# A change to a kernel

A Trainium2 kernel in raw Bass. Each change is traced through the code before it is run; then its result is given, and at the end why.

## The inputs

From the reference program:

~~~python
D_MODEL = 1024
BATCH = 1
SEQ = 256
DEPTH = 2
N_MIXERS = 2
N_HEADS = 16
HEAD_DIM = D_MODEL // N_HEADS
Q_BLOCK = 128
CONV_WIDTH = 3
D_FF = 4 * D_MODEL
PLE_DIM = 256
N_ATTN = (DEPTH + 1) // 2
N_CONV = DEPTH // 2
RMS_EPS = 1e-6
NEG_INF = -1e30
CHUNK = 64
N_A_LAYERS = DEPTH // 2
N_B_LAYERS = DEPTH - N_A_LAYERS
RWKV_HEAD = 64
RWKV_HEADS = D_MODEL // RWKV_HEAD
DECAY_LORA = 64
A_LORA = 64
GATE_LORA = 160
LNX_EPS = 64e-5
DA_HEAD_DIM = 64
DA_HEADS = D_MODEL // (2 * DA_HEAD_DIM)
DA_V_DIM = 2 * DA_HEAD_DIM
ROPE_DIM = DA_HEAD_DIM // 4
ROPE_THETA = 500000.0
SUBLN_EPS = 1e-5
D_FF_2 = ((8 * D_MODEL + 3 * 256 - 1) // (3 * 256)) * 256
NORM_EPS = 1e-6
_drawn_inputs = setup_inputs
def setup_inputs(seed=0):
    out = dict(first_inputs(seed))
    for name, value in second_inputs(seed + 1).items():
        if name != "x":
            out[name + "_2"] = value
    return out
def setup_inputs(seed=0):
    import zlib
    import numpy as np
    out = dict(_drawn_inputs(seed))
    spreads = {}
    factors = {'g_mix_2': 6.025,
     'g_ffn_2': 40.462,
     'rw_w1_2': 24.266,
     'rw_w2_2': 23.449,
     'rw_a0_2': 6.699,
     'rw_k_k_2': 123.078,
     'rw_k_a_2': 4.032,
     'rw_lnx_w_2': 200.0,
     'rw_lnx_b_2': 200.0,
     'kv_g_2': 200.0,
     'k_norm_g_2': 200.0,
     'da_q_norm_g_2': 200.0,
     'da_lam_q1_2': 4.24,
     'da_lam_k1_2': 3.249,
     'da_lam_q2_2': 46.01,
     'da_lam_k2_2': 8.0,
     'da_subln_g_2': 200.0,
     'rw_w0_2': 3.651}
    for name, (base, spread) in spreads.items():
        noise = np.random.default_rng([zlib.crc32(name.encode()), seed]).standard_normal(out[name].shape)
        drawn = base * np.exp(spread * noise) if base else spread * noise
        out[name] = __import__('jax').numpy.asarray(drawn.astype(out[name].dtype))
    for name, factor in factors.items():
        out[name] = (out[name] * factor).astype(out[name].dtype)
    return out
~~~

## The kernel

This version passes the check below. Parts that the changes do not touch are left out, as marked.

~~~python
import concourse.bass as bass
from concourse import mybir
import math
import numpy as np
F32 = mybir.dt.float32
F32R = mybir.dt.float32r
ALU = mybir.AluOpType
ACT = mybir.ActivationFunctionType
AX = mybir.AxisListType
D = 1024
S = 256
NH = 16
NCHUNK_LOG = 5
NEG = -1.0e30
EM05 = 0.6065306597126334
LAM_INIT = 0.8 - 0.6 * math.exp(-0.3)
C_ID2 = 0
C_M1 = 256
C_LV = 512
C_SUI = 1152
C_BD = 1408
C_CM = 1536
C_DM = 1664
C_TRI = 1792
C_ONE = 1920
C_COS = 2048
C_SIN = 2064
C_N = 2080
# ... lines 29 to 53 left out
class Eng:
    def __init__(self, sem):
        self.sem, self.n, self.ops, self.seen = sem, 0, [], {}
    def wait(self, *toks):
        for t in toks:
            if t is None:
                continue
            if isinstance(t, list):
                self.wait(*t)
                continue
            sem, val = t
            if self.seen.get(sem.name, 0) < val:
                self.seen[sem.name] = val
                self.ops.append(lambda e, sem=sem, val=val: e.wait_ge(sem, val))
    def go(self, fn, *toks):
        self.wait(*toks)
        self.ops.append(fn)
    def do(self, fn, *toks):
        self.wait(*toks)
        self.n += 1
        self.ops.append(lambda e: fn(e).then_inc(self.sem, 1))
        return (self.sem, self.n)
    def play(self, e):
        for f in self.ops:
            f(e)
NSPLIT, NSTAGE, NPAR = 5, 5, 3
LOOK = NSPLIT - 1
# ... lines 81 to 88 left out
    pe, ve, ac, po, sp = ctx["engines"]
# ... lines 90 to 92 left out
        def _(e):
            sp.play(e)
        @block.gpsimd
        def _(e):
            po.play(e)
        @block.scalar
        def _(e):
            ac.play(e)
        @block.vector
        def _(e):
            ve.play(e)
        @block.tensor
        def _(e):
            pe.play(e)
def emit(nc, A, out, ctx, stop=None, dbg=None):
    off = [nc.sbuf_base() if callable(nc.sbuf_base) else nc.sbuf_base]
    off[0] = (off[0] + 63) // 64 * 64
    end = nc.sbuf_usable_end() if callable(nc.sbuf_usable_end) else nc.sbuf_usable_end
    def at(name, where, shape, dt=F32):
        return nc.alloc_sbuf_tensor_at(name, shape, dt, offset=where)
    def place(nbytes):
        o = off[0]
        off[0] += (nbytes + 31) // 32 * 32
        assert off[0] <= end, (off[0], end)
        return o
    def sb(name, shape, dt=F32):
        n = 4
        for x in shape[1:]:
            n *= x
        return at(name, place(n), shape, dt)
    sem_n = [0]
    def sem(name):
        sem_n[0] += 1
        return nc.alloc_semaphore(name)
    PS = nc.alloc_psum_tensor("PS", [128, 4096], F32)
    def bank(b, lo=0, hi=512, p0=0, p1=128):
        return PS[p0:p1, b * 512 + lo:b * 512 + hi]
    pe, ve, ac, po, sp = (Eng(sem(f"s_{x}")) for x in ("pe", "ve", "ac", "po", "sp"))
    ctx["engines"] = (pe, ve, ac, po, sp)
    SH = [sb(f"SH{i}", [128, 1024], F32R) for i in range(NSPLIT)]
    SL = [sb(f"SL{i}", [128, 1024], F32R) for i in range(NSPLIT)]
    ST = [sb(f"ST{i}", [128, 1024]) for i in range(NSTAGE)]
    PR = [sb(f"PR{i}", [128, 1024]) for i in range(NPAR)]
    CC = sb("CC", [128, C_N])
    IDR = sb("IDR", [128, 128], F32R)
    CMR = sb("CMR", [128, 128], F32R)
    DMR = sb("DMR", [128, 128], F32R)
    X = sb("X", [128, 2, D])
    SM = sb("SM", [128, 736])
    SBT = sb("SBT", [128, S])
    DG = sb("DG", [128, 2, 128])
    ASZ = 8256
    arena = place(14 * ASZ)
    def ar(name, slot, shape, dt=F32, extra=0):
        return at(name, arena + slot * ASZ + extra, shape, dt)
    XS = [(ar(f"XH{i}", 2 * i, [128, 8, S], F32R), ar(f"XL{i}", 2 * i + 1, [128, 8, S], F32R)) for i in range(2)]
    ID = CC[:, 0:128]
    def small(lo, n=1):
        return SM[:, lo:lo + n]
    s_stage = [sem(f"s_st{i}") for i in range(NSTAGE)]
    s_par = [sem(f"s_pr{i}") for i in range(NPAR)]
    s_misc = [0]
    def dma_once(dst, src, *toks, eng=None):
        s_misc[0] += 1
        s = sem(f"s_m{s_misc[0]}")
        (eng or sp).go(lambda e: e.dma_start(dst, src).then_inc(s, 16), *toks)
        return (s, 16)
    gains = []
    units = []
    params = []
    def u(src, cols=1024, p0=0, p1=128, gain=None):
        units.append(([(p0, p1, cols, src)], p0, p1, cols))
        gains.append(gain)
    def rows(w, kb, c0, c1):
        return w[kb * 128:(kb + 1) * 128, c0:c1]
# ... lines 168 to 174 left out
    def mlp_units(i):
        def down(g):
            for k in range(8):
                u(rows(A["w_mlp_down"][i], g * 8 + k, 0, 1024))
        for g in range(4):
            for k in range(8):
                u(rows(A["w_mlp_up"][i], k, g * 1024, g * 1024 + 1024), gain=8 + 24 * i + k)
            if g:
                down(g - 1)
        down(3)
    def ple_units(i):
        for k in range(2):
            u(rows(A["w_ple_proj"][i], k, 0, 1024))
        for k in range(8):
            u(rows(A["w_ple_gate"][i], k, 0, 1024), gain=16 + 24 * i + k)
    FG = [512] * 5 + [256]
# ... lines 191 to 242 left out
    def prow(src, n=1024):
        params.append((src, n))
# ... lines 245 to 257 left out
    def par_load():
        i = par_at[0]
        if i >= len(params):
            return
        par_at[0] += 1
        src, n = params[i]
        sp.go(lambda e: e.dma_start(PR[i % NPAR][:, 0:n], src.partition_broadcast(128)).then_inc(s_par[i % NPAR], 16),
              par_free.get(i - NPAR))
    def param():
        i = par_at[1]
        par_at[1] += 1
        assert i < par_at[0]
        return PR[i % NPAR], (s_par[i % NPAR], 16 * (i // NPAR + 1)), i
    def par_done(i, *toks):
        par_free[i] = list(toks)
        if par_at[0] == i + NPAR:
            par_load()
# ... lines 275 to 281 left out
        parts, p0, p1, cols = units[i]
        t, s = ST[i % NSTAGE], s_stage[i % NSTAGE]
        sp.wait(split_tok.get(i - NSTAGE))
        base = stage_cnt.get(i % NSTAGE, 0)
# ... lines 286 to 311 left out
        _, p0, p1, cols = units[i]
# ... lines 313 to 330 left out
    def take_group(n):
        i = n_used[0]
        n_used[0] += n
        while n_split[0] <= min(i + LOOK, len(units) - 1):
            unit_split()
        assert n_split[0] >= i + n
        return [(j, SH[j % NSPLIT], SL[j % NSPLIT]) for j in range(i, i + n)]
    def take():
        r = take_group(1)[0]
        pe.wait(split_tok[r[0]])
        return r
    def mm(o, l, r, start, stop, skip=True):
        pe.go(lambda e: e.matmul(o, l, r, start=start, stop=stop, skip_group_check=skip))
    def mm_t(o, l, r, start, stop, skip=True):
        return pe.do(lambda e: e.matmul(o, l, r, start=start, stop=stop, skip_group_check=skip))
    def mm3(o, l, r, start, stop):
        mm(o, l[0], r[0], start, False)
        mm(o, l[0], r[1], False, False)
        return mm_t(o, l[1], r[0], False, stop)
    def tr(o, i):
        pe.go(lambda e: e.transpose(o, i, ID))
    def tr_t(o, i):
        return pe.do(lambda e: e.transpose(o, i, ID))
    def kind_a(xs, kbs, banks, first=True, last=True, xt=None, end=False):
        tok = [None, None]
        kbs = list(kbs)
        groups = [[k] for k in kbs]
        if xt is not None and len(kbs) >= 3:
            groups = [kbs[0:3]] + [[k] for k in kbs[3:]]
        if end:
            cut = sum(len(g) for g in groups) - 3
            groups = [g for g in groups if g[-1] < kbs[0] + cut] + [kbs[cut:]]
        assert sum(len(g) for g in groups) == len(kbs)
        for g in groups:
            us = take_group(len(g))
            for m in range(2):
                if xt is not None and g is groups[0]:
                    pe.wait(xt[m])
                for k, (i, h, l) in zip(g, us):
                    pe.wait(split_tok[i])
                    for n in range(2):
                        ls = [x[:, k, m * 128:(m + 1) * 128] for x in xs]
                        rs = [x[:, n * 512:(n + 1) * 512] for x in (h, l)]
                        tok[m] = mm3(bank(banks[2 * m + n]), ls, rs, first and k == kbs[0], last and k == kbs[-1])
            for i, _, _ in us:
                pe_done[i] = tok[1]
        return tok
    def kind_b(xs, kbs, banks, nblk=8):
        for k in kbs:
            i, h, l = take()
            for f in range(nblk):
                o = bank(banks[f // 2], (f % 2) * 256, (f % 2) * 256 + 256)
                ls = [x[:, f * 128:(f + 1) * 128] for x in (h, l)]
                rs = [x[:, k, :] for x in xs]
                tok = mm3(o, ls, rs, k == kbs[0] and f % 2 == 0, k == kbs[-1] and f % 2 == 1)
            pe_done[i] = tok
        return tok
    t_cc = dma_once(CC[:, :], A["consts"])
    GT = small(656, 80)
    t_gt = dma_once(GT, A["gains"])
    t_x = dma_once(X[:, :, :], A["x"][0].rearrange("(m p) d -> p m d", p=128))
    BFO = small(600, 16)
# ... lines 393 to 398 left out
    MH = small(639)
    t_mh = ve.do(lambda e: e.memset(MH, -0.5))
    MHW = small(560, 32)
    t_mhw = ve.do(lambda e: e.memset(MHW, -0.5))
    pe.wait(t_cc, t_idr, t_cmr, t_dmr)
    ve.wait(t_cc)
    po.wait(t_cc, t_mh, t_mhw)
    bfree = {b: None for b in range(8)}
    xfree = [None, None]
    JK = ar("JK", 4, [128, 2, D])
    jk_free = [None]
    xtok = [t_x, t_x]
    def rstd(dst, src, n, eps, *toks):
        w = dst.shape[-1]
        a = ve.do(lambda e: e.tensor_scalar(dst, src, 1.0 / n, eps, ALU.mult, ALU.add), *toks)
        return po.do(lambda e: e.tensor_tensor(dst, dst, MHW[:, 0:w], ALU.pow), a)
    def squares(src, m, dst, *toks):
        return ac.do(lambda e: e.activation(JK[:, m, :], src, ACT.Square, accum_out=dst), *toks, jk_free[0])
    def transpose_split(src, stok, m, banks, xs, outf=None, *toks):
        st = stok if isinstance(stok, tuple) and isinstance(stok[0], list) else (stok, stok)
        cs = slice(m * 128, m * 128 + 128)
        r = []
        for n in range(2):
            pe.wait(bfree[banks[n]], st[n])
            for b in range(4):
                t = tr_t(bank(banks[n], b * 128, b * 128 + 128), src[:, n * 512 + b * 128:n * 512 + b * 128 + 128])
            if outf is None:
                ps = bank(banks[n]).rearrange("p (b t) -> p b t", b=4)
                bs = slice(4 * n, 4 * n + 4)
                h = ac.do(lambda e, ps=ps, bs=bs: e.activation(xs[0][:, bs, cs], ps, ACT.Copy), t, *toks)
                l = ve.do(lambda e, ps=ps, bs=bs: e.tensor_tensor(xs[1][:, bs, cs], ps, xs[0][:, bs, cs].bitcast(F32), ALU.subtract), h, *toks)
                bfree[banks[n]] = l
                r += [h, l]
        if outf is not None:
            ps = PS[:, banks[0] * 512:banks[0] * 512 + 1024].rearrange("p (b t) -> p b t", b=8)
            assert banks[1] == banks[0] + 1
            r = outf(m, ps, t)
            bfree[banks[0]] = bfree[banks[1]] = r
        return r
    XN = ar("XN", 5, [128, 2, D])
    xn_free = [None, None]
    RT_ = small(500, 2)
    xparts = [None, None]
    def norm_t(p, xs_i, base, outf=None):
        r = []
        st = [rstd(small(500 + m), small(500 + m), D, 1e-6, squares(X[:, m, :], m, small(500 + m), xtok[m])) for m in range(2)]
        c = []
        for m in range(2):
            ss = small(500 + m)
            if p is None:
                c.append(ve.do(lambda e, m=m, ss=ss: e.tensor_scalar(XN[:, m, :], X[:, m, :], ss, None, ALU.mult), st[m], xn_free[m]))
            else:
                c.append(ve.do(lambda e, m=m, ss=ss: e.scalar_tensor_tensor(XN[:, m, :], X[:, m, :], ss, p[0][:, :], ALU.mult, ALU.mult),
                               st[m], p[1], xn_free[m]))
        if p is not None:
            par_done(p[2], c[1])
        for m in range(2):
            q = transpose_split(XN[:, m, :], c[m], m, (base + 2 * m, base + 2 * m + 1), XS[xs_i] if outf is None else None,
                                outf, xfree[xs_i])
            xn_free[m] = q
            r.append(q)
        pe.wait(r)
        return r
    def raw_t(base):
        r = [transpose_split(X[:, m, :], xparts[m], m, (base + 2 * m, base + 2 * m + 1), XS[0], None, xfree[0]) for m in range(2)]
        sq = [squares(X[:, m, :], m, small(500 + m), xtok[m], rt_free[0]) for m in range(2)]
        return r, rstd(RT_, RT_, D, 1e-6, sq)
    rt_free = [None]
    def row_scale(tok, b):
        a = [ve.do(lambda e, m=m: e.tensor_scalar(DG[:, m, :], ID, small(500 + m), None, ALU.mult), tok, sbt_free[0]) for m in range(2)]
        pe.wait(bfree[b], a)
        for m in range(2):
            t = mm_t(bank(b, m * 128, m * 128 + 128), CC[:, C_ONE:C_ONE + 128], DG[:, m, :], True, True)
        r = ve.do(lambda e: e.tensor_copy(SBT[:, :], bank(b, 0, 256)), t, sbt_free[0])
        bfree[b] = r
        return r
    sbt_free = [None]
    SQ = small(506, 4)
    S2, S4, RQ = small(510, 2), small(512, 2), small(514, 2)
    def powers(tok):
        a = ve.do(lambda e: e.tensor_tensor(S2, RT_, RT_, ALU.mult), tok)
        return ve.do(lambda e: e.tensor_tensor(S4, S2, S2, ALU.mult), a)
    def add_norm(p, banks, tok, src=None, pw=None):
# ... lines 482 to 518 left out
        par_done(gi, V0)
    def wait_banks(bs):
        pe.wait(*[bfree[b] for b in bs])
    def debug(name, aps, toks):
        for dst, src in aps:
            t = dma_once(dst, src, *toks)
            finals.append(t)
        raise Stop
    finals = []
    ctx["finals"] = finals
    def attention(QT, KT, V, tq, tk, tv, diff, aug, ON, vfree):
        E = [ar(f"E{diff}{i}", 6, [128, 384], F32, 1536 * i) for i in range(4)]
        PT = [ar(f"PT{diff}{i}", 7, [128, 384], F32, 1536 * i) for i in range(3)]
        PC = [ar(f"PC{diff}{i}", *((7, [128, 384], F32, 1536 * (3 + i)) if i < 2 else (6, [128, 384], F32, 6144))) for i in range(3)]
        NM = small(0, 32)
        RS = small(32, 32)
        RI = small(64, 32)
        NL = small(96, 32)
        st, ex, pt, pvs = {}, {}, {}, {}
        efree, ptfree, pcfree = {}, {}, {}
        res = {}
        MR = DMR if diff else CMR
# ... lines 541 to 580 left out
        def flip(j):
            b = 4 + j % 2
            src = PC[j % 3] if diff else E[j % 4]
            wait_banks([b])
            pe.wait(ex[("p", j)] if diff else ex[j])
            for t in range(3):
                k = tr_t(bank(b, 128 * t, 128 * t + 128), src[:, 128 * t:128 * t + 128])
# ... lines 588 to 636 left out
    FL = small(128, 32)
# ... lines 638 to 643 left out
    FE, FN = small(160, 32), small(192, 32)
# ... lines 645 to 657 left out
    CF = ar("CF", 8, [16, 4, S])
    CR = ar("CR", 8, [16, 4, S], F32R, 4096)
    AQ = ar("AQ", 9, [4, 16, S], F32R)
    AK = ar("AK", 11, [4, 16, S], F32R)
# ... lines 662 to 668 left out
    o2 = po.do(lambda e: e.memset(AK[:, :, :].bitcast(F32), 1.0))
    po.wait(o1, o2)
    taug = []
    for r in range(2):
        taug.append(dma_once(AQ[r:r + 1, :, :], CR[:, r, :], a, o1, o2, eng=po))
        taug.append(dma_once(AK[2 + r:3 + r, :, :], CR[:, 2 + r, :], a, o1, o2, eng=po))
    QT, KT = ar("QT0", 4, [128, 8, S]), ar("KT0", 5, [128, 8, S])
    V0 = ar("V0", 13, [128, 2, D])
    def evac_b(dst, banks, tok, scale, *toks):
        a = ac.do(lambda e: e.activation(dst[:, 0:4, :], PS[:, banks[0] * 512:banks[0] * 512 + 1024].rearrange("p (b t) -> p b t", b=4),
                                         ACT.Copy, scale=scale), tok, *toks)
        b = ve.do(lambda e: e.tensor_scalar(dst[:, 4:8, :], PS[:, banks[2] * 512:banks[2] * 512 + 1024].rearrange("p (b t) -> p b t", b=4),
                                            scale, None, ALU.mult), tok, *toks)
        for k in banks[0:2]:
            bfree[k] = a
        for k in banks[2:4]:
            bfree[k] = b
        return [a, b]
    def evac_a(dst, banks, tok, *toks, scaled=False):
        sc = small(500) if scaled else 1.0
        a = ac.do(lambda e: e.activation(dst[:, 0, :], PS[:, banks[0] * 512:banks[0] * 512 + 1024], ACT.Copy, scale=sc), tok[0], *toks)
        if scaled:
            b = ve.do(lambda e: e.tensor_scalar(dst[:, 1, :], PS[:, banks[2] * 512:banks[2] * 512 + 1024], small(501), None, ALU.mult), tok[1], *toks)
        else:
            b = ve.do(lambda e: e.tensor_copy(dst[:, 1, :], PS[:, banks[2] * 512:banks[2] * 512 + 1024]), tok[1], *toks)
        bfree[banks[0]] = bfree[banks[1]] = a
        bfree[banks[2]] = bfree[banks[3]] = b
        return [a, b]
# ... lines 697 to 705 left out
    xfree[0] = t[1]
    pe.wait(taug)
    ON = ar("ON0", 2, [128, 2, D])
    ro = attention(QT, KT, V0, tq, tk, tv, 0, (AQ, AK), ON, None)
    last_pe = (pe.sem, pe.n)
    xt = [transpose_split(ON[:, m, :], ro[m], m, (2 * m, 2 * m + 1), XS[0], None, xfree[0]) for m in range(2)]
    q = xt[1]
    jk_free[0] = last_pe
    xn_free[0] = xn_free[1] = last_pe
    wait_banks([4, 5, 6, 7])
    xfree[1] = q
    t = kind_a(XS[0], range(8), (4, 5, 6, 7), xt=xt, end=True)
    xfree[0] = t[1]
# ... lines 719 to 721 left out
    HR = [ar(f"HR{i}", 6 + i, [128, 8, S]) for i in range(2)]
    HU = ar("HU", 8, [128, 8, S])
    HX = [(ar(f"HXH{i}", 9 + 2 * i, [128, 8, S], F32R), ar(f"HXL{i}", 10 + 2 * i, [128, 8, S], F32R)) for i in range(2)]
    hx_free = [None, None]
    hr_free = [None]
    emb = []
    def mlp(layer, po_):
        xt, rt = raw_t(0)
        pw = powers(rt)
        PTT = ar(f"PTT{layer}", 13, [128, 2, S])
        PH = ar(f"PTH{layer}", 13, [128, 2, S], F32R, 2048)
        PL = ar(f"PTL{layer}", 13, [128, 2, S], F32R, 4096)
        lt = dma_once(PTT[:, :, :], A["pT"][layer].rearrange("(k p) t -> p k t", p=128), xtok)
        lb = ve.do(lambda e: e.tensor_copy(PH[:, :, :], PTT[:, :, :]), lt)
        lc = ve.do(lambda e: e.tensor_tensor(PL[:, :, :], PTT[:, :, :], PH[:, :, :].bitcast(F32), ALU.subtract), lb)
        pe.wait(xt)
        hx = {}
        R = HR[0]
# ... lines 740 to 753 left out
        def down(g):
            wait_banks([4, 5, 6, 7] if g == 0 else [])
            pe.wait(hx[g])
            t = kind_a(HX[g % 2], range(8), (4, 5, 6, 7), first=g == 0, last=g == 3, end=g == 3)
            hx_free[g % 2] = t[1]
            return t
# ... lines 760 to 768 left out
        wait_banks([0, 1, 2, 3])
        pe.wait(lb, lc)
        emb.append(kind_a((PH, PL), range(2), (0, 1, 2, 3)))
        add_norm(po_, (4, 5, 6, 7), t, pw=pw)
        rt_free[0] = xtok[1]
    def ple(i, pp):
        SG, EE = ar(f"SG{i}", 6, [128, 2, D]), ar(f"EE{i}", 7, [128, 2, D])
        te = emb.pop()
        xt, rt = raw_t(4)
        wait_banks([4, 5, 6, 7])
        tg = kind_a(XS[0], range(8), (4, 5, 6, 7), xt=xt, end=True)
        xfree[0] = tg[1]
# ... lines 781 to 788 left out
        hr_free[0] = ts[1]
        add_norm(pp, None, ts, EE)
        hr_free[0] = xtok[1]
# ... lines 792 to 798 left out
    xt, rt = raw_t(0)
    pe.wait(xt)
    CG = ar("CG", 6, [128, 8, S])
    ZP = ar("ZP", 7, [128, 8, S])
    ZC = ar("ZC", 8, [128, 8, S])
    ZB = ar("ZB", 9, [128, 8, S])
# ... lines 805 to 813 left out
        bs = slice(4 * z, 4 * z + 4)
# ... lines 815 to 830 left out
    xfree[0] = t
    q = []
    for z in range(2):
        bs = slice(4 * z, 4 * z + 4)
# ... lines 835 to 837 left out
        c = ac.do(lambda e, bs=bs: e.activation(XS[1][0][:, bs, :], ZB[:, bs, :], ACT.Copy), b, xfree[1])
        dd = ve.do(lambda e, bs=bs: e.tensor_tensor(XS[1][1][:, bs, :], ZB[:, bs, :], XS[1][0][:, bs, :].bitcast(F32), ALU.subtract), c, xfree[1])
        q += [c, dd]
    hr_free[0] = dd
    hx_free[0] = hx_free[1] = dd
    pe.wait(q)
    wait_banks([4, 5, 6, 7])
    t = kind_a(XS[1], range(8), (4, 5, 6, 7), end=True)
    xfree[1] = t[1]
    add_norm(param(), (4, 5, 6, 7), t)
    if stop == "conv":
        debug("x", [(dbg, X[:, :, :])], xtok)
    mlp(1, param())
    ple(1, param())
    if stop == "ple1":
        debug("x", [(dbg, X[:, :, :])], xtok)
    xend = xtok[1]
    t_mu = dma_once(small(256, 48), A["rw_muT"], c3)
    HT = ar("HT", 6, [128, 8, S + 1])
    HH = ar("HH", 7, [128, 8, S])
    XI = ar("XI", 8, [128, 8, S])
    z0 = ve.do(lambda e: e.memset(HT[:, :, 0:1], 0.0), hr_free[0], xend)
    def to_ht(m, ps, t):
        cs = slice(1 + m * 128, 1 + m * 128 + 128)
        if m == 0:
            return ac.do(lambda e: e.activation(HT[:, :, cs], ps, ACT.Copy), t, hr_free[0], xend)
        return ve.do(lambda e: e.tensor_copy(HT[:, :, cs], ps), t, hr_free[0], xend)
    th = norm_t(param(), 0, 0, to_ht)
    t_hh = ve.do(lambda e: e.tensor_tensor(HH[:, :, :], HT[:, :, 0:S], HT[:, :, 1:S + 1], ALU.subtract), th, z0, xend)
    xi_free = [xend]
    XM = XS + [(ar("XH2", 9, [128, 8, S], F32R), ar("XL2", 10, [128, 8, S], F32R))]
    xfree.append(xend)
    def mix(i, xs_i, fast=False):
        xh, xl = XM[xs_i]
        for j in range(8):
            t = ve.do(lambda e, j=j: e.scalar_tensor_tensor(XI[:, j, :], HH[:, j, :], small(256 + 8 * i + j), HT[:, j, 1:S + 1],
                                                            ALU.mult, ALU.add), t_hh, t_mu, xi_free[0])
        a = ac.do(lambda e: e.activation(xh[:, :, :], XI[:, :, :], ACT.Copy), t, xfree[xs_i])
        lo = ve if fast else po
        b = lo.do(lambda e: e.tensor_tensor(xl[:, :, :], XI[:, :, :], xh[:, :, :].bitcast(F32), ALU.subtract), t, a, xfree[xs_i])
        xi_free[0] = [a, b]
        return [a, b]
    SG, AG, GG = ar("SGR", 9, [128, 2, D]), ar("AGR", 10, [128, 2, D]), ar("GGR", 11, [128, 2, D])
    LH = ar("LH", 4, [128, 1, S], F32R)
    LL = ar("LL", 4, [128, 1, S], F32R, 1024)
    LF = ar("LF", 4, [128, 2, S], F32, 2048)
    GH = ar("GH", 4, [128, 1, S], F32R, 4096)
    GL = ar("GL", 4, [128, 1, S], F32R, 5120)
    GH2 = ar("GH2", 4, [128, 1, S], F32R, 6144)
    GL2 = ar("GL2", 4, [128, 1, S], F32R, 7168)
    KN = ar("KN", 12, [128, 2, D])
    KK = ar("KK", 13, [128, 2, D])
    m2 = mix(2, 0, fast=True)
    wait_banks([0, 1, 2, 3])
    pe.wait(m2)
    tk = kind_a(XM[0], range(8), (0, 1, 2, 3))
    xfree[0] = tk[1]
    m1 = mix(1, 1)
    m4 = mix(4, 2)
    i, h, l = take()
    wait_banks([4, 5, 6, 7])
    pe.wait(m1, xend)
    for k in range(8):
        t1 = mm3(bank(4, 0, 256), [x[:, k * 128:k * 128 + 128] for x in (h, l)], [x[:, k, :] for x in XM[1]], k == 0, k == 7)
    xfree[1] = t1
    pe.wait(m4)
    for k in range(8):
        t2 = mm3(bank(5, 0, 256), [x[:, k * 128:k * 128 + 128] for x in (h, l)], [x[:, k, :] for x in XM[2]], k == 0, k == 7)
    pe_done[i] = t2
    a = ac.do(lambda e: e.activation(LF[0:64, 0, :], bank(4, 0, 256, 0, 64), ACT.Tanh), t1, xend, jk_free[0])
    b = ac.do(lambda e: e.activation(LF[64:128, 0, :], bank(5, 0, 256, 64, 128), ACT.Copy), t2, xend)
    bfree[4], bfree[5] = a, b
    c = ac.do(lambda e: e.activation(LH[:, 0, :], LF[:, 0, :], ACT.Copy), a, b)
    dd = ve.do(lambda e: e.tensor_tensor(LL[:, 0, :], LF[:, 0, :], LH[:, 0, :].bitcast(F32), ALU.subtract), c, xend)
    lf_read = [c, dd]
    ek = evac_a(KN, (0, 1, 2, 3), tk, xend)
    m5 = mix(5, 0)
    m0 = mix(0, 1)
    i, h, l = take()
    pe.wait(c, dd)
    for which in range(2):
        kp = (64 * which, 64 * which + 64)
        base = 4 - 4 * which
        wait_banks([base, base + 1, base + 2, base + 3])
        tt = []
        for m in range(2):
# ... lines 924 to 949 left out
    xfree[0] = t
# ... lines 951 to 972 left out
    tgg = evac_a(GG, (0, 1, 2, 3), tt, xend)
    def bc32(x):
        return x.unsqueeze(2).to_broadcast([128, 32, 64])
    def hd(x):
        return x[:, :, :].rearrange("p m (h d) -> p (m h) d", d=64)
    kkp, kkt, kki = param()
    kap, kat, kai = param()
    NS = small(320, 32)
    TT = ar("TT", 4, [128, 2, D])
# ... lines 982 to 985 left out
    pe.wait(m0)
    kind_a(XM[1], range(4), (4, 5, 6, 7), last=False)
    wait_banks([0, 1, 2, 3])
    pe.wait(t_sg)
    def cumsum(col):
        for b4 in range(4):
            m, n = b4 // 2, b4 % 2
            t = mm_t(bank(b4), CC[:, col:col + 128], SG[:, m, n * 512:n * 512 + 512], True, True)
        return t
    t = cumsum(C_SUI + 128)
    trr = kind_a(XM[1], range(4, 8), (4, 5, 6, 7), first=False)
    xfree[1] = trr[1]
    PI = ar("PI", 8, [128, 2, D])
    PP = ar("PP", 7, [128, 2, D])
    PX = ar("PX", 2, [128, 2, D])
    ps2 = PS[:, 0:2048].rearrange("p (m d) -> p m d", m=2)
    t_pi = ac.do(lambda e: e.activation(PI[:, :, :], ps2, ACT.Exp, scale=EM05), t, m3)
    t_pp = ac.do(lambda e: e.activation(PP[:, :, :], ps2, ACT.Exp, scale=-EM05), m3)
    for b4 in range(4):
        bfree[b4] = t_pp
    c = ve.do(lambda e: e.tensor_reduce(NS, hd(TT), AX.X, ALU.add), b)
    c = ve.do(lambda e: e.tensor_scalar(NS, NS, 1e-24, None, ALU.max), c)
    c = po.do(lambda e: e.tensor_tensor(NS, NS, MHW, ALU.pow), c)
    t_kk = ve.do(lambda e: e.tensor_tensor(hd(KK), hd(KK), bc32(NS), ALU.mult), c)
    a = [ve.do(lambda e, m=m: e.scalar_tensor_tensor(TT[:, m, :], AG[:, m, :], 1.0, kap[:, :], ALU.subtract, ALU.mult), t_ag, kat, t_kk) for m in range(2)]
    par_done(kai, a[1])
    t_k = ve.do(lambda e: e.scalar_tensor_tensor(KN[:, :, :], TT[:, :, :], 1.0, KN[:, :, :], ALU.add, ALU.mult), a)
    t_b = po.do(lambda e: e.tensor_tensor(AG[:, :, :], AG[:, :, :], KK[:, :, :], ALU.mult), t_kk, a)
    RN = ar("RN", 5, [128, 2, D])
    er = evac_a(RN, (4, 5, 6, 7), trr, xn_free)
    wait_banks([4, 5, 6, 7])
    pe.wait(m3)
    kind_a(XM[0], range(2), (4, 5, 6, 7), last=False)
    wait_banks([0, 1, 2, 3])
    t = cumsum(C_SUI)
    t_px = ac.do(lambda e: e.activation(PX[:, :, :], ps2, ACT.Exp, scale=-EM05), t, xfree[1])
    for b4 in range(4):
        bfree[b4] = t_px
    wait_banks([0])
    pe.wait(t_pp)
    for p in range(8):
        for m in range(2):
            t = mm_t(bank(0, p * 4 + 2 * m, p * 4 + 2 * m + 2), PP[:, m, p * 128:p * 128 + 128], CC[:, 63:128:64], True, True)
    PE_ = small(384, 32)
    t_pe = ve.do(lambda e: e.tensor_copy(PE_, bank(0, 0, 32)), t)
    bfree[0] = t_pe
    tvv = kind_a(XM[0], range(2, 8), (4, 5, 6, 7), first=False)
    xfree[0] = tvv[1]
    rkp, rkt, rki = param()
    BO = small(352, 32)
    a = ve.do(lambda e: e.tensor_tensor(TT[:, :, :], RN[:, :, :], KN[:, :, :], ALU.mult), er, t_k)
    a = [ve.do(lambda e, m=m: e.tensor_tensor(TT[:, m, :], TT[:, m, :], rkp[:, :], ALU.mult), a, rkt) for m in range(2)]
    par_done(rki, a[1])
    t_bo = ve.do(lambda e: e.tensor_reduce(BO, hd(TT), AX.X, ALU.add), a)
    ta_ = ve.do(lambda e: e.scalar_tensor_tensor(KK[:, :, :], KK[:, :, :], -1.0, PX[:, :, :], ALU.mult, ALU.mult), t_px, t_b)
    tb_ = ve.do(lambda e: e.tensor_tensor(AG[:, :, :], AG[:, :, :], PI[:, :, :], ALU.mult), t_b, t_pi)
    tk_ = po.do(lambda e: e.tensor_tensor(KN[:, :, :], KN[:, :, :], PI[:, :, :], ALU.mult), t_pi, t_bo)
    tr_ = ve.do(lambda e: e.tensor_tensor(RN[:, :, :], RN[:, :, :], PP[:, :, :], ALU.mult), t_pp, t_bo)
    VN = ar("VN", 6, [128, 2, D])
    ev = evac_a(VN, (4, 5, 6, 7), tvv, m3)
    nat_ready = [tb_, tk_, tr_, ta_] + ev
    Ra, Aa, Ba, Ka = RN, KK, AG, KN
    allp = [t for t in (tvv[1], trr[1], t)]
    free_slots = {0: [0, 1, 2, 3], 1: [4, 7, 8, 9]}
    class Set:
        pass
    sets = []
    for s in range(2):
        Z_ = Set()
        Z_.s = s
        sl = free_slots[s]
        def cut(name, j, extra, shape):
            return ar(f"{name}_{s}", sl[j], shape, F32, extra)
# ... lines 1059 to 1070 left out
        Z_.ET = cut("ET", 3, 6144, [128, 4, 128])
        Z_.free = [nat_ready, allp]
        Z_.bk = [4 * s + k for k in range(4)]
        sets.append(Z_)
    sui2 = CC[:, C_SUI:C_SUI + 256].unsqueeze(1).to_broadcast([128, 2, 256])
    y_tok = []
    def pair(p, z):
        b0, b1, b2, b3 = z.bk
        fr = z.free
        pc = slice(p * 128, p * 128 + 128)
        wait_banks([b0, b1])
        pe.wait(nat_ready)
        for m in range(2):
            for x, src in enumerate((Aa, Ra, Ba, Ka)):
# ... lines 1085 to 1128 left out
        wait_banks([b3])
        pe.wait(mg, ev)
        for m in range(2):
            for hl in range(2):
# ... lines 1133 to 1206 left out
        for c in range(3):
            if c:
                pe.wait(ets, tc_)
                tf = mm_t(bank(b0, c * 64, c * 64 + 64), z.ET[:, c, :], z.TC[:, c - 1, :], False, True)
            tc_ = ve.do(lambda e, c=c: e.tensor_scalar(z.TC[:, c, :], bank(b0, c * 64, c * 64 + 64), small(384 + 4 * p + c), None, ALU.mult), tf, t_pe, fr)
            bd2 = CC[:, C_BD:C_BD + 128].rearrange("p (h v) -> p h v", h=2)
            tb2 = ve.do(lambda e, c=c: e.tensor_tensor(z.TB[:, c, :].rearrange("p (h v) -> p h v", h=2),
                                                       z.TC[:, c, :].unsqueeze(1).to_broadcast([128, 2, 64]), bd2, ALU.mult), tc_, fr)
            pe.wait(tb2, qt)
            c1 = c + 1
            m, cc = c1 // 2, c1 % 2
            t = mm_t(bank(b3, m * 128, m * 128 + 128, 64 * cc, 64 * cc + 64), z.QT[:, m * 128 + cc * 64:m * 128 + cc * 64 + 64],
                     z.TB[:, c, :], False, True)
            yield
        bfree[b0] = tc_
        y = ac.do(lambda e: e.activation(Ra[:, :, pc], bank(b3, 0, 256).rearrange("p (m t) -> p m t", m=2), ACT.Copy), t)
        bfree[b3] = y
        z.free = [y, t, (ve.sem, ve.n), (po.sem, po.n)]
        y_tok.append(y)
    def run(gens):
        gens = list(gens)
        while gens:
            for g in list(gens):
                try:
                    next(g)
                except StopIteration:
                    gens.remove(g)
    for p in range(0, 8, 2):
        run([pair(p, sets[0]), pair(p + 1, sets[1])])
    scan_done = [sets[0].free, sets[1].free]
    if stop == "scan":
        debug("x", [(dbg, Ra[:, :, :])], y_tok)
    Y = Ra
    MU, VR = small(416, 32), small(448, 32)
    YY = ar("YYY", 4, [128, 2, D])
    a = ve.do(lambda e: e.tensor_reduce(MU, hd(Y), AX.X, ALU.add), y_tok)
    a = ve.do(lambda e: e.tensor_scalar(MU, MU, 1.0 / 64, None, ALU.mult), a)
    a = ve.do(lambda e: e.tensor_tensor(hd(Y), hd(Y), bc32(MU), ALU.subtract), a)
    b = ac.do(lambda e: e.activation(YY[:, :, :], Y[:, :, :], ACT.Square), a, scan_done)
    c = ve.do(lambda e: e.tensor_reduce(VR, hd(YY), AX.X, ALU.add), b)
    c = rstd(VR, VR, 64, 64e-5, c)
    t_bv = po.do(lambda e: e.tensor_tensor(hd(VN), hd(VN), bc32(BO), ALU.mult), scan_done, t_bo)
    a = ve.do(lambda e: e.tensor_tensor(hd(Y), hd(Y), bc32(VR), ALU.mult), c)
    lw, lwt, lwi = param()
    lb, lbt, lbi = param()
    res = []
    for m in range(2):
        b = ve.do(lambda e, m=m: e.tensor_tensor(Y[:, m, :], Y[:, m, :], lw[:, :], ALU.mult), a, lwt)
        b = ve.do(lambda e, m=m: e.tensor_tensor(Y[:, m, :], Y[:, m, :], lb[:, :], ALU.add), b, lbt)
        b = ve.do(lambda e, m=m: e.tensor_tensor(Y[:, m, :], Y[:, m, :], VN[:, m, :], ALU.add), b, t_bv)
        b = ve.do(lambda e, m=m: e.tensor_tensor(Y[:, m, :], Y[:, m, :], GG[:, m, :], ALU.mult), b, tgg)
        res.append(b)
    par_done(lwi, b)
    par_done(lbi, b)
    for m in range(2):
        q = transpose_split(Y[:, m, :], res[m], m, (2 * m, 2 * m + 1), XS[0], None, scan_done)
        pe.wait(q)
    xn_free[0] = xn_free[1] = q
    jk_free[0] = c
    wait_banks([4, 5, 6, 7])
    t = kind_a(XS[0], range(8), (4, 5, 6, 7))
    xfree[0] = xfree[1] = t[1]
    def add_plain(banks, tok, scaled=False):
        for m in range(2):
            d_ = []
            for n in range(2):
                x_, o_ = X[:, m, n * 512:n * 512 + 512], bank(banks[2 * m + n])
                if scaled:
                    d_.append(ve.do(lambda e, x_=x_, o_=o_, m=m: e.scalar_tensor_tensor(x_, o_, small(500 + m), x_, ALU.mult, ALU.add), tok[m]))
                else:
                    d_.append(ve.do(lambda e, x_=x_, o_=o_: e.tensor_tensor(x_, x_, o_, ALU.add), tok[m]))
                bfree[banks[2 * m + n]] = d_[n]
            xparts[m] = ([d_[0]], [d_[1]])
            xtok[m] = d_[1]
    add_plain((4, 5, 6, 7), t)
    if stop == "rwkv":
        debug("x", [(dbg, X[:, :, :])], xtok)
    hr_free[0] = [scan_done, t[1], q, res, t_bv]
    hx_free[0] = hx_free[1] = hr_free[0]
    def ffn():
        xt, rt = raw_t(0)
        tsb = row_scale(rt, 4)
        pe.wait(xt)
        hx = {}
        R = HR[0]
        def act(g, tok):
            nb = FG[g] // 128
            xh, xl = HX[g % 2]
            gp = PS[:, 0:nb * 256].rearrange("p (b t) -> p b t", b=nb)
            up = PS[:, nb * 256:2 * nb * 256].rearrange("p (b t) -> p b t", b=nb)
            sb = SBT[:, :].unsqueeze(1).to_broadcast([128, nb, S])
            a = ve.do(lambda e: e.tensor_tensor(R[:, 0:nb, :], gp, sb, ALU.mult), tok, tsb, hr_free[0])
            sbt_free[0] = a
            a = ac.do(lambda e: e.activation(R[:, 0:nb, :], R[:, 0:nb, :], ACT.Silu), a)
            b = ve.do(lambda e: e.tensor_tensor(HU[:, 0:nb, :], up, R[:, 0:nb, :], ALU.mult), a, tok, hr_free[0])
            for k in range(4):
                bfree[k] = [a, b]
            c = ac.do(lambda e: e.activation(xh[:, 0:nb, :], HU[:, 0:nb, :], ACT.Copy), b, hx_free[g % 2])
            d_ = ve.do(lambda e: e.tensor_tensor(xl[:, 0:nb, :], HU[:, 0:nb, :], xh[:, 0:nb, :].bitcast(F32), ALU.subtract), b, c, hx_free[g % 2])
            hr_free[0] = d_
            hx[g] = [c, d_]
        def down(g):
            if g == 0:
                wait_banks([4, 5, 6, 7])
            pe.wait(hx[g])
            t = kind_a(HX[g % 2], range(FG[g] // 128), (4, 5, 6, 7), first=g == 0, last=g == len(FG) - 1)
            hx_free[g % 2] = t[1]
            return t
        for g, n in enumerate(FG):
            wait_banks([0, 1, 2, 3])
            t = kind_b(XS[0], range(8), (0, 1, 2, 3), nblk=2 * n // 128)
            if g == len(FG) - 1:
                xfree[0] = t
            act(g, t)
            if g:
                down(g - 1)
        t = down(len(FG) - 1)
        add_plain((4, 5, 6, 7), t, scaled=True)
        rt_free[0] = xtok[1]
# ... lines 1326 to 1329 left out
    LQ = ar("LQ", 8, [128, 4, 64])
    LM = small(232, 8)
# ... lines 1332 to 1334 left out
    QG = ar("QG", 8, [128, 3, 128], F32, 1024)
# ... lines 1336 to 1338 left out
    NLAM = LM[:, 4:5]
# ... lines 1340 to 1347 left out
    xt, rt = raw_t(0)
    QK = ar("QK", 6, [128, 2, D])
    QS = ar("QS", 7, [128, 2, D])
    RT = ar("RT", 8, [128, 5, 2 * 16 * 8], F32, 3072)
# ... lines 1352 to 1354 left out
    def qk_rope(tok, banks, gi, scale, DT):
        e1 = evac_a(QK, banks, tok, qk_free[0], scaled=True)
        NQ = small(464 - 208, 32)
# ... lines 1358 to 1376 left out
            def to(m, ps, t):
                cs = slice(m * 128, m * 128 + 128)
                return ac.do(lambda e: e.activation(DT[:, :, cs], ps, ACT.Copy, scale=scale), t, fdone)
# ... lines 1380 to 1391 left out
    xfree[0] = t3[1]
# ... lines 1393 to 1400 left out
    NO = small(144, 16)
# ... lines 1402 to 1407 left out
    xt = [transpose_split(ON2[:, m, :], c, m, (2 * m, 2 * m + 1), XS[0], None, xfree[0]) for m in range(2)]
    q = xt[1]
    jk_free[0] = c
    wait_banks([4, 5, 6, 7])
    t = kind_a(XS[0], range(8), (4, 5, 6, 7), xt=xt, end=True)
    xfree[0] = t[1]
    add_plain((4, 5, 6, 7), t)
    hr_free[0] = hx_free[0] = hx_free[1] = [t[1], q]
# ... lines 1416 to 1438 left out
def kernel(**inputs):
    import concourse.bacc as bacc
    from concourse.bass_utils import run_bass_kernel_spmd
    nc = bacc.Bacc("TRN2", target_bir_lowering=False, num_devices=1)
    arrays = host_arrays(inputs)
    A = {n: nc.dram_tensor("in_" + n, a.shape, mybir.dt.from_np(a.dtype), kind="ExternalInput").ap() for n, a in arrays.items()}
    out = nc.dram_tensor("out_x", (1, S, D), F32, kind="ExternalOutput").ap()
    program(nc, A, out)
    r = run_bass_kernel_spmd(nc, [{"in_" + n: a for n, a in arrays.items()}], core_ids=[0])
    return r.results[0]["out_x"]
~~~

## The check

Each version is built for the chip and then run in the instruction-level simulator with its race detector on. The run must end, and the outputs must be finite and agree with the reference within bounds. A version can fail by a data race, a semaphore race, a deadlock, NaN or inf, wrong values, a read of memory that it has not written, or a refusal by the build. The simulator fills memory that was never written with NaN and refuses most reads of bytes that still belong to an earlier tile.

## Change 1, to the kernel above

~~~diff
--- before.py
+++ after.py
@@ -864,19 +864,22 @@
         return ve.do(lambda e: e.tensor_copy(HT[:, :, cs], ps), t, hr_free[0], xend)
     th = norm_t(param(), 0, 0, to_ht)
     t_hh = ve.do(lambda e: e.tensor_tensor(HH[:, :, :], HT[:, :, 0:S], HT[:, :, 1:S + 1], ALU.subtract), th, z0, xend)
-    xi_free = [xend]
+    xi_free = [xend, xend]
     XM = XS + [(ar("XH2", 9, [128, 8, S], F32R), ar("XL2", 10, [128, 8, S], F32R))]
     xfree.append(xend)
-    def mix(i, xs_i, fast=False):
+    def mix(i, xs_i):
         xh, xl = XM[xs_i]
-        for j in range(8):
-            t = ve.do(lambda e, j=j: e.scalar_tensor_tensor(XI[:, j, :], HH[:, j, :], small(256 + 8 * i + j), HT[:, j, 1:S + 1],
-                                                            ALU.mult, ALU.add), t_hh, t_mu, xi_free[0])
-        a = ac.do(lambda e: e.activation(xh[:, :, :], XI[:, :, :], ACT.Copy), t, xfree[xs_i])
-        lo = ve if fast else po
-        b = lo.do(lambda e: e.tensor_tensor(xl[:, :, :], XI[:, :, :], xh[:, :, :].bitcast(F32), ALU.subtract), t, a, xfree[xs_i])
-        xi_free[0] = [a, b]
-        return [a, b]
+        r = []
+        for g in range(2):
+            bs = slice(4 * g, 4 * g + 4)
+            for j in range(4 * g, 4 * g + 4):
+                t = ve.do(lambda e, j=j: e.scalar_tensor_tensor(XI[:, j, :], HH[:, j, :], small(256 + 8 * i + j), HT[:, j, 1:S + 1],
+                                                                ALU.mult, ALU.add), t_hh, t_mu, xi_free[g])
+            a = ac.do(lambda e, bs=bs: e.activation(xh[:, bs, :], XI[:, bs, :], ACT.Copy), t, xfree[xs_i])
+            r.append((g, bs, a))
+        for g, bs, a in r:
+            xi_free[g] = ve.do(lambda e, bs=bs: e.tensor_tensor(xl[:, bs, :], XI[:, bs, :], xh[:, bs, :].bitcast(F32), ALU.subtract), a, xfree[xs_i])
+        return [r[0][2], r[1][2], xi_free[0], xi_free[1]]
     SG, AG, GG = ar("SGR", 9, [128, 2, D]), ar("AGR", 10, [128, 2, D]), ar("GGR", 11, [128, 2, D])
     LH = ar("LH", 4, [128, 1, S], F32R)
     LL = ar("LL", 4, [128, 1, S], F32R, 1024)
@@ -887,7 +890,7 @@
     GL2 = ar("GL2", 4, [128, 1, S], F32R, 7168)
     KN = ar("KN", 12, [128, 2, D])
     KK = ar("KK", 13, [128, 2, D])
-    m2 = mix(2, 0, fast=True)
+    m2 = mix(2, 0)
     wait_banks([0, 1, 2, 3])
     pe.wait(m2)
     tk = kind_a(XM[0], range(8), (0, 1, 2, 3))
@@ -1010,7 +1013,7 @@
     a = [ve.do(lambda e, m=m: e.scalar_tensor_tensor(TT[:, m, :], AG[:, m, :], 1.0, kap[:, :], ALU.subtract, ALU.mult), t_ag, kat, t_kk) for m in range(2)]
     par_done(kai, a[1])
     t_k = ve.do(lambda e: e.scalar_tensor_tensor(KN[:, :, :], TT[:, :, :], 1.0, KN[:, :, :], ALU.add, ALU.mult), a)
-    t_b = po.do(lambda e: e.tensor_tensor(AG[:, :, :], AG[:, :, :], KK[:, :, :], ALU.mult), t_kk, a)
+    t_b = ve.do(lambda e: e.tensor_tensor(AG[:, :, :], AG[:, :, :], KK[:, :, :], ALU.mult), t_kk, a)
     RN = ar("RN", 5, [128, 2, D])
     er = evac_a(RN, (4, 5, 6, 7), trr, xn_free)
     wait_banks([4, 5, 6, 7])
@@ -1029,21 +1032,25 @@
     PE_ = small(384, 32)
     t_pe = ve.do(lambda e: e.tensor_copy(PE_, bank(0, 0, 32)), t)
     bfree[0] = t_pe
-    tvv = kind_a(XM[0], range(2, 8), (4, 5, 6, 7), first=False)
-    xfree[0] = tvv[1]
     rkp, rkt, rki = param()
     BO = small(352, 32)
+    tb_ = ve.do(lambda e: e.tensor_tensor(AG[:, :, :], AG[:, :, :], PI[:, :, :], ALU.mult), t_b, t_pi)
     a = ve.do(lambda e: e.tensor_tensor(TT[:, :, :], RN[:, :, :], KN[:, :, :], ALU.mult), er, t_k)
+    kind_a(XM[0], range(2, 4), (4, 5, 6, 7), first=False, last=False)
     a = [ve.do(lambda e, m=m: e.tensor_tensor(TT[:, m, :], TT[:, m, :], rkp[:, :], ALU.mult), a, rkt) for m in range(2)]
     par_done(rki, a[1])
+    kind_a(XM[0], range(4, 5), (4, 5, 6, 7), first=False, last=False)
     t_bo = ve.do(lambda e: e.tensor_reduce(BO, hd(TT), AX.X, ALU.add), a)
+    kind_a(XM[0], range(5, 6), (4, 5, 6, 7), first=False, last=False)
     ta_ = ve.do(lambda e: e.scalar_tensor_tensor(KK[:, :, :], KK[:, :, :], -1.0, PX[:, :, :], ALU.mult, ALU.mult), t_px, t_b)
-    tb_ = ve.do(lambda e: e.tensor_tensor(AG[:, :, :], AG[:, :, :], PI[:, :, :], ALU.mult), t_b, t_pi)
-    tk_ = po.do(lambda e: e.tensor_tensor(KN[:, :, :], KN[:, :, :], PI[:, :, :], ALU.mult), t_pi, t_bo)
+    kind_a(XM[0], range(6, 7), (4, 5, 6, 7), first=False, last=False)
     tr_ = ve.do(lambda e: e.tensor_tensor(RN[:, :, :], RN[:, :, :], PP[:, :, :], ALU.mult), t_pp, t_bo)
+    tvv = kind_a(XM[0], range(7, 8), (4, 5, 6, 7), first=False)
+    xfree[0] = tvv[1]
+    tk_ = ve.do(lambda e: e.tensor_tensor(KN[:, :, :], KN[:, :, :], PI[:, :, :], ALU.mult), t_pi, t_bo)
     VN = ar("VN", 6, [128, 2, D])
     ev = evac_a(VN, (4, 5, 6, 7), tvv, m3)
-    nat_ready = [tb_, tk_, tr_, ta_] + ev
+    nat_ready = [tb_, tk_, tr_, ta_]
     Ra, Aa, Ba, Ka = RN, KK, AG, KN
     allp = [t for t in (tvv[1], trr[1], t)]
     free_slots = {0: [0, 1, 2, 3], 1: [4, 7, 8, 9]}
@@ -1231,40 +1238,58 @@
                     next(g)
                 except StopIteration:
                     gens.remove(g)
-    for p in range(0, 8, 2):
-        run([pair(p, sets[0]), pair(p + 1, sets[1])])
+    lw, lwt, lwi = param()
+    lb, lbt, lbi = param()
+    y_res = [[], []]
+    def finish(d, toks):
+        def cols(x):
+            return x[:, :, 256 * d:256 * d + 256].rearrange("p m (h v) -> p m h v", v=64)
+        def row(x):
+            return x[:, 256 * d:256 * d + 256].unsqueeze(1).to_broadcast([128, 2, 256])
+        def st(base):
+            return small(base, 32).rearrange("p (m h) -> p m h", m=2)[:, :, 4 * d:4 * d + 4]
+        def b64(x):
+            return x.unsqueeze(3).to_broadcast([128, 2, 4, 64])
+        y, y2 = cols(Ra), Ra[:, :, 256 * d:256 * d + 256]
+        yq = KK[:, :, 256 * d:256 * d + 256]
+        mu, vr, bo = st(416), st(448), st(352)
+        bv = po.do(lambda e: e.tensor_tensor(cols(VN), cols(VN), b64(bo), ALU.mult), toks, t_bo)
+        a = ve.do(lambda e: e.tensor_reduce(mu, y, AX.X, ALU.add), toks)
+        yield
+        a = ve.do(lambda e: e.tensor_scalar(mu, mu, 1.0 / 64, None, ALU.mult), a)
+        yield
+        a = ve.do(lambda e: e.tensor_tensor(y, y, b64(mu), ALU.subtract), a)
+        yield
+        b = ac.do(lambda e: e.activation(yq, y2, ACT.Square), a)
+        c = ve.do(lambda e: e.tensor_reduce(vr, cols(KK), AX.X, ALU.add), b)
+        yield
+        c = ve.do(lambda e: e.tensor_scalar(vr, vr, 1.0 / 64, 64e-5, ALU.mult, ALU.add), c)
+        mh = MHW[:, 0:8].rearrange("p (m h) -> p m h", m=2)
+        c = po.do(lambda e: e.tensor_tensor(vr, vr, mh, ALU.pow), c)
+        yield
+        c = ve.do(lambda e: e.tensor_tensor(y, y, b64(vr), ALU.mult), c)
+        yield
+        c = ve.do(lambda e: e.tensor_tensor(y2, y2, row(lw), ALU.mult), c, lwt)
+        yield
+        c = ve.do(lambda e: e.tensor_tensor(y2, y2, row(lb), ALU.add), c, lbt)
+        yield
+        c = ve.do(lambda e: e.tensor_tensor(y2, y2, VN[:, :, 256 * d:256 * d + 256], ALU.add), c, bv)
+        yield
+        y_res[d // 2].append(ve.do(lambda e: e.tensor_tensor(y2, y2, GG[:, :, 256 * d:256 * d + 256], ALU.mult), c, tgg))
+    for d in range(4):
+        run([pair(2 * d, sets[0]), pair(2 * d + 1, sets[1])] + ([finish(d - 1, y_tok[2 * d - 2:2 * d])] if d else []))
+    run([finish(3, y_tok[6:8])])
+    par_done(lwi, y_res)
+    par_done(lbi, y_res)
     scan_done = [sets[0].free, sets[1].free]
     if stop == "scan":
         debug("x", [(dbg, Ra[:, :, :])], y_tok)
-    Y = Ra
-    MU, VR = small(416, 32), small(448, 32)
-    YY = ar("YYY", 4, [128, 2, D])
-    a = ve.do(lambda e: e.tensor_reduce(MU, hd(Y), AX.X, ALU.add), y_tok)
-    a = ve.do(lambda e: e.tensor_scalar(MU, MU, 1.0 / 64, None, ALU.mult), a)
-    a = ve.do(lambda e: e.tensor_tensor(hd(Y), hd(Y), bc32(MU), ALU.subtract), a)
-    b = ac.do(lambda e: e.activation(YY[:, :, :], Y[:, :, :], ACT.Square), a, scan_done)
-    c = ve.do(lambda e: e.tensor_reduce(VR, hd(YY), AX.X, ALU.add), b)
-    c = rstd(VR, VR, 64, 64e-5, c)
-    t_bv = po.do(lambda e: e.tensor_tensor(hd(VN), hd(VN), bc32(BO), ALU.mult), scan_done, t_bo)
-    a = ve.do(lambda e: e.tensor_tensor(hd(Y), hd(Y), bc32(VR), ALU.mult), c)
-    lw, lwt, lwi = param()
-    lb, lbt, lbi = param()
-    res = []
-    for m in range(2):
-        b = ve.do(lambda e, m=m: e.tensor_tensor(Y[:, m, :], Y[:, m, :], lw[:, :], ALU.mult), a, lwt)
-        b = ve.do(lambda e, m=m: e.tensor_tensor(Y[:, m, :], Y[:, m, :], lb[:, :], ALU.add), b, lbt)
-        b = ve.do(lambda e, m=m: e.tensor_tensor(Y[:, m, :], Y[:, m, :], VN[:, m, :], ALU.add), b, t_bv)
-        b = ve.do(lambda e, m=m: e.tensor_tensor(Y[:, m, :], Y[:, m, :], GG[:, m, :], ALU.mult), b, tgg)
-        res.append(b)
-    par_done(lwi, b)
-    par_done(lbi, b)
-    for m in range(2):
-        q = transpose_split(Y[:, m, :], res[m], m, (2 * m, 2 * m + 1), XS[0], None, scan_done)
-        pe.wait(q)
+    res = [transpose_split(Ra[:, m, :], ([y_res[0]], [y_res[1]]), m, (2 * m, 2 * m + 1), XS[0], None, scan_done) for m in range(2)]
+    q = res[1]
     xn_free[0] = xn_free[1] = q
-    jk_free[0] = c
+    jk_free[0] = scan_done
     wait_banks([4, 5, 6, 7])
-    t = kind_a(XS[0], range(8), (4, 5, 6, 7))
+    t = kind_a(XS[0], range(8), (4, 5, 6, 7), xt=res, end=True)
     xfree[0] = xfree[1] = t[1]
     def add_plain(banks, tok, scaled=False):
         for m in range(2):
@@ -1281,7 +1306,7 @@
     add_plain((4, 5, 6, 7), t)
     if stop == "rwkv":
         debug("x", [(dbg, X[:, :, :])], xtok)
-    hr_free[0] = [scan_done, t[1], q, res, t_bv]
+    hr_free[0] = [scan_done, t[1], q, y_res]
     hx_free[0] = hx_free[1] = hr_free[0]
     def ffn():
         xt, rt = raw_t(0)
~~~

### Trace

1. The hunks, in order.
- `mix`: `XI` is handled in two halves of four blocks, `xi_free` gets two entries, the low part always runs on `ve`, and four tokens return.
- The `m2` call loses `fast=True`.
- `t_b` moves from `po` to `ve` (`AG`, slot 10).
- The V projection is cut into ranges 2-4, 4-5, 5-6, 6-7 and 7-8 on banks 4-7, between vector ops. `tb_` moves earlier, `tk_` moves to `ve`, and `nat_ready` loses `ev`.
- A generator `finish` normalises 256 columns at a time beside the next two pairs. It touches `Ra` (slot 5), `KK` (slot 13), `VN` (slot 6), `GG` (slot 11), and small columns 352, 416 and 448.
- The final transposes take per-half tokens, and `kind_a` gets `xt=res, end=True`.
- `jk_free` and `hr_free` are changed.

2. `mix`, trip g=0: four vector ops write `XI` blocks 0-3, `a` copies them on `ac`, then g=1 does the same for blocks 4-7. The two subtractions follow, each waiting on its own `a`, which waited on the last `t` of its half. Can the next mix overwrite `XI` under an `ac` read? It waits on `xi_free[g]`, the subtraction token, and that subtraction had waited for `a`. Both readers are covered. `xh` and `xl` are locals of each call and `bs` is bound by default, so late playback sees the right values. The return reads `xi_free` after the loop, so both low halves are in the list.

3. Users of those tokens: `pe.wait(m2)`, `pe.wait(m1, xend)` and `pe.wait(m0)` flatten lists. `t_pi` overwrites `XI` in slot 8 and waits on `m3`; `t_pp` overwrites `HH` in slot 7 and waits on `m3`; `ev` overwrites `HT` in slot 6 and waits on `m3`. Every `HT` and `HH` read of a mix precedes its `a` tokens. The call that makes `m3` is in left-out lines.

4. `t_b` on `ve` waits on `t_kk` and both `a`, so `TT` has read `AG` first. `tb_` waits on `t_b` and `t_pi`, then rewrites `AG`. `ta_` rewrites `KK` after `t_b`. `tk_` rewrites `KN` after `t_bo`, whose chain read `KN`. `tr_` does likewise for `RN`. Each same-engine dependence carries a semaphore wait; the Trainium skill's VectorE page says that the DRAIN alone does not make a same-engine read-after-write safe.

5. V projection flags. The old first part `range(2)` starts with `first=True`. Range 2-4 has `first=False, last=False`; 4-5, 5-6 and 6-7 are the same; 7-8 has `last=True`. Start is therefore set only on k=0 and stop only on k=7. No printed PE instruction for another group enters banks 4-7 between them. `tvv` is the last call's result, and `t` is still the `PP` matmul token when `allp` is built.

6. Can interleaving lock the queues? `take_group(1)` splits up to unit i+4, which reuses the buffer of unit i-1, already recorded in `pe_done`. The vector ops between wait on `er`, `t_k`, `t_px`, `rkt` and `t_pp`, all emitted earlier. Printed engine tokens always name instructions already queued, so in-order queues give no cycle. The body of `unit_split` is left out.

7. Dropping `ev` from `nat_ready`: who still protects `VN` and banks 4-7? `pe.wait(mg, ev)` stands after `wait_banks([b3])` before the `VN` matmuls. Banks 4 and 5 carry the `ac` token and 6 and 7 the `ve` token in `bfree`; `wait_banks([b0, b1])` covers 4 and 5. The first waits for banks 6 and 7 are in left-out lines of `pair`. Set slots 0-3, 4, 7, 8 and 9 exclude slot 6, and their old readers are covered: `TT` through `t_bo` in `tr_`, `PI` by `tb_` and `tk_`, `PP` by `tr_` and `t`, `PX` by `ta_`.

8. Parameters: with kk at index k, `lw` is k+3 and `lb` is k+4. Their loads are queued by `par_done(kki)` and `par_done(kai)`, before the moved `param()` calls; the first is in left-out lines but precedes the same `param` sequence. `par_done(rki)` can queue k+5, which leaves the buffers of k+3 and k+4 alone. The later `par_done(lwi, y_res)` passes four tokens in nested lists, which `wait` flattens.

9. `finish` columns. At d=1, `finish(0, y_tok[0:2])` takes columns 0-255, pairs 0 and 1, while pairs 2 and 3 own 256-511. At d=2, `finish(1, y_tok[2:4])` takes 256-511. Last, `finish(3, y_tok[6:8])` takes 768-1023. `y_tok` has both entries whichever set ends first. Statistics index m*16+h, h from 4d to 4d+3, matching `hd` and `BO`. The square output and the reduction use the same `KK` columns.

10. Is `KK` or `VN` still being read when overwritten? `Aa` is `KK`, and PE reads it for each pair. `y` waits for the pair's final matmul, and the Trainium skill's TensorE page says matmuls complete in program order, so earlier PE reads of those columns are over. `bv` waits for both `y` tokens before rewriting `VN`; the square waits through `a`. Any non-PE read of `Aa` in the pair would be in left-out lines.

11. Inside `finish`: the `po` pow waits on `c`, the normalising multiply waits on pow, the `VN` add waits on `bv`, and the `GG` multiply waits on `tgg`. Operands have at most three free dimensions, [2,4,64], with the broadcast last, fitting the engine's patterns. All `po` operands are SBUF. `y`, `y2`, `mu` and `vr` are never rebound before playback. Small 384-415 holds `PE_`; 416-479 does not overlap it or `BO` at 352-383.

12. Transposes: the stok is a tuple whose first member is a list, so half n waits on `y_res[n]`. Half 0 is columns 0-511, from d=0 and 1; half 1 from d=2 and 3. `XS[0]` lies in slots 0 and 1 of set 0, and writes wait on `scan_done`. `kind_a` groups come out as [0,1,2], [3], [4], [5,6,7]: eight units. In the first group m=0 waits on `res[0]` and m=1 on `res[1]`, replacing the removed `pe.wait(q)`. A group of three splits to i+4, again needing only `pe_done` i-1.

13. Later reuse: `JK` in slot 4 waits on `scan_done`, covering set 1, and `YY` is gone. `xn_free` becomes `res[1]`, after all transposes. `HR[0]` over `VN` waits on `y_res`, which follows both `bv` and the add. `GG` in slot 11 is read only before `y_res`.

14. No printed line leaves an access open. The riskiest is the square into `KK` during the scan; it is closed by `toks` through `y` and the per-pair column split. What remains is hidden use inside `pair` of small 416-479, of whole-width `Aa`, or of banks 6 and 7. The forecast is a pass.

Verdict before the run: it passes the check (chance of passing: 86 in 100).

### Result

The version passed the check.

## Why change 1 passed

A near version failed with a data race:

~~~text
RaceCondition: Single-core race (core 0)
WRITE(YQ_169) without proper synchronization with prior op READ(AGR_126) which is Pool instruction #60, but this WRITE is only synchronized with Pool instructions through #59.
Prior Instruction I-1631 :  PL TensorTensor wait:S[s_po]>=50 out=[dt.float32@BB_0_150_set:[[512, 128], [1, 256]]] in=[dt.float32@AGR_126_set+256:[[2048, 128], [64, 2], [0, 2], [1, 64]], dt.float32@CC_67_set+1408:[[2080, 128], [0, 2], [1, 128]]] op=AluOpType.mult  update:S[s_po]++1
[cut]
~~~

From that version to this one:

~~~diff
--- before.py
+++ after.py
@@ -1252,4 +1252,5 @@
             return x.unsqueeze(3).to_broadcast([128, 2, 4, 64])
         y, y2 = cols(Ra), Ra[:, :, 256 * d:256 * d + 256]
+        yq = KK[:, :, 256 * d:256 * d + 256]
         mu, vr, bo = st(416), st(448), st(352)
         bv = po.do(lambda e: e.tensor_tensor(cols(VN), cols(VN), b64(bo), ALU.mult), toks, t_bo)
@@ -1260,7 +1261,6 @@
         a = ve.do(lambda e: e.tensor_tensor(y, y, b64(mu), ALU.subtract), a)
         yield
-        b = ac.do(lambda e: e.activation(YQ[:, :, :], y2, ACT.Square), a, yq_free[0])
-        c = ve.do(lambda e: e.tensor_reduce(vr, YQ[:, :, :].rearrange("p m (h v) -> p m h v", v=64), AX.X, ALU.add), b)
-        yq_free[0] = c
+        b = ac.do(lambda e: e.activation(yq, y2, ACT.Square), a)
+        c = ve.do(lambda e: e.tensor_reduce(vr, cols(KK), AX.X, ALU.add), b)
         yield
         c = ve.do(lambda e: e.tensor_scalar(vr, vr, 1.0 / 64, 64e-5, ALU.mult, ALU.add), c)
@@ -1277,6 +1277,4 @@
         yield
         y_res[d // 2].append(ve.do(lambda e: e.tensor_tensor(y2, y2, GG[:, :, 256 * d:256 * d + 256], ALU.mult), c, tgg))
-    YQ = ar("YQ", 10, [128, 2, 256])
-    yq_free = [nat_ready]
     for d in range(4):
         run([pair(2 * d, sets[0]), pair(2 * d + 1, sets[1])] + ([finish(d - 1, y_tok[2 * d - 2:2 * d])] if d else []))
~~~

The easiest place to break was the scratch for the squares in `finish`, which runs while the next two pairs are still scanning. This version writes `yq = KK[:, :, 256 * d:256 * d + 256]`, the columns of the two finished pairs. The write waits on `a`, whose chain starts from both `y` tokens in `toks`.

The near version wrote `YQ = ar("YQ", 10, [128, 2, 256])` instead. Slot 10 also holds `AG`, which is `Ba`. YQ is 512 contiguous elements per partition, so it lies on `AG` columns 0-511 of m=0, whatever `d` is. Its extra wait, `yq_free = [nat_ready]`, covers the producers of `AG`, not its readers in `pair`.

The message names such a reader: I-1631, Pool instruction #60, reads `AGR_126` from element 256 while the YQ write is ordered with Pool only through #59. Element 256 is the first column of pair 2, which runs beside `finish(0, ...)`. Every `finish` would also have written these same bytes.

The deciding rule comes from the message: a write must be ordered after every earlier reader of its bytes on another engine. With `KK`, columns of live pairs are never written, and those of finished pairs lie behind `y`.

On a chip. No chip run of this version is shown, and a pass in the simulator leaves that open.

The trace in hindsight. The forecast was right. Step 10 decided it, with the column split of step 9. A false statement stands in step 11: "with the broadcast last" holds for `b64`, but `row(lw)` and `row(lb)` unsqueeze at 1, so their broadcast is the first free dimension of [2,256]. The other numbers recount correctly, including the groups [0,1,2], [3], [4], [5,6,7] and the parameter indices k+3 and k+4. Steps 3, 6, 7, 8 and 10 rested partly on left-out lines: the call that makes `m3`, `unit_split`, the first waits for banks 6 and 7, `par_done(kki)`, and any non-PE reads of `Aa`. For this checker, the pass settles those doubts and step 14's about small 416-479.

To carry over. When post-processing is interleaved with a running loop, check that its scratch overlaps only columns whose readers on every engine are finished; waiting on the producers of the old tensor is not enough.
